# A change to a kernel

A Trainium2 kernel in raw Bass. Each change is traced through the code before it is run; then its result is given, and at the end why.

## The inputs

From the reference program:

~~~python
D_MODEL = 1024
BATCH = 1
SEQ = 512
DEPTH = 1
PLE_DIM = 256
HEAD_DIM = 64
D_CONF = 3 * D_MODEL // 8
D_SHORT = 3 * D_MODEL // 8
D_POOL = D_MODEL - D_CONF - D_SHORT
D_IN = 2 * D_CONF + 3 * D_SHORT + D_POOL
IN_SPLITS = tuple(int(v) for v in np.cumsum([D_CONF, D_CONF, D_SHORT, D_SHORT, D_SHORT]))
CONF_KERNEL = 31
SHORT_KERNEL = 3
POOL_WINDOWS = (2, 4, 8, 16)
N_POOL_GROUPS = len(POOL_WINDOWS)
POOL_GROUP = D_POOL // N_POOL_GROUPS
N_EXPERTS = 32
TOP_K = 4
D_EXPERT = D_MODEL
SWIGLU_LIMIT = 7.0
SWIGLU_ALPHA = 1.702
MOE_BLOCK = 128
LN_EPS = 1e-5
DEEPNORM_ALPHA = float((2 * DEPTH) ** 0.25)
DEEPNORM_BETA = float((8 * DEPTH) ** -0.25)
ATTN_WIDTH = D_MODEL // 2
ATTN_HEADS = 8
ATTN_HEAD_DIM = ATTN_WIDTH // ATTN_HEADS
DILATED_PAIRS = ((128, 1), (512, 4), (2048, 16))
ATTN_BLOCK = 128
ROPE_THETA = 10000.0
HGRN_WIDTH = D_MODEL - ATTN_WIDTH
HGRN_EXPAND = 128
HGRN_HEADS = HGRN_WIDTH // HGRN_EXPAND
HGRN_CHUNK = 16
NORM_EPS = 1e-6
def setup_inputs(seed=0):
    out = dict(first_inputs(seed))
    for name, value in second_inputs(seed + 1).items():
        if name != "x":
            out[name + "_2"] = value
    return out
def setup_inputs(seed=0):
    import zlib
    import numpy as np
    out = dict(_drawn_inputs(seed))
    spreads = {}
    factors = {'conv_a_b': 2.698,
     'ln_a_b': 3.908,
     'router_b': 2.71,
     'b_gate_up': 7.932,
     'b_down': 5.238,
     'norm1_w_2': 4.296,
     'hgrn_norm_w_2': 6.846,
     'norm2_w_2': 13.47,
     'final_norm_w_2': 7.444}
    for name, (base, spread) in spreads.items():
        noise = np.random.default_rng([zlib.crc32(name.encode()), seed]).standard_normal(out[name].shape)
        drawn = base * np.exp(spread * noise) if base else spread * noise
        out[name] = __import__('jax').numpy.asarray(drawn.astype(out[name].dtype))
    for name, factor in factors.items():
        out[name] = (out[name] * factor).astype(out[name].dtype)
    return out
~~~

## The kernel

This version passes the check below. Parts that the changes do not touch are left out, as marked.

~~~python
from contextlib import ExitStack
import numpy as np
import concourse.bass as bass
from concourse import mybir
ALU = mybir.AluOpType
ACT = mybir.ActivationFunctionType
AX = mybir.AxisListType
F32 = mybir.dt.float32
F32R = mybir.dt.float32r
I32 = mybir.dt.int32
U32 = mybir.dt.uint32
P = 128
S = 512
D = 1024
KT = D // P
TT = S // P
# ... lines 17 to 31 left out
BLOCKS = (S * TOPK + E * (CAP - 1)) // CAP
TABLE = BLOCKS + 4
LEAST_BLOCKS = -(-S * TOPK // CAP)
MAX_PER_EXPERT = -(-S // CAP)
META = 64
NB_META = 57
META_T = META - 1
META_LAST = META - 2
CHUNKS = 2
ROUNDS = 3
GU_PIECES = 8
PIECES = 12
# ... lines 44 to 49 stand in the diff
HEADS = 8
DH = 64
SCALE = DH ** -0.5
HG_HEADS = 4
LEVELS = 9
AHEAD = 4
TILE_LEVELS = 7
VT_STEPS = [3 * KT, 3 * KT + 4, 4 * KT] + [4 * KT + (3 * n + 1) // 2 for n in range(1, 22)] + [8 * KT] * 9
VT_ORDER = [(g, k) for g in range(4) for k in range(KT)] \
    + [(g, k) for half in range(2) for g in (4, 5) for k in range(4 * half, 4 * half + 4)] \
    + [(g, k) for g in (6, 7) for k in range(KT)]
VT_DONE = [next(u for u in range(HEADS * TT) if VT_STEPS[u + 1] > VT_ORDER.index((g, KT - 1))) for g in range(3, 8)]
# ... lines 62 to 66 left out
CH = 4096
HW = CH // 2
# ... lines 69 to 76 left out
AT_ROW = [q * S - P * (q * (q - 1) // 2) for q in range(TT + 1)]
AT_HEAD = AT_ROW[TT]
FFN_HALVES = FFN_T + FFN_T // 2
FRAW = 3
FPAIRS = 3
# ... lines 82 to 101 left out
def build(nc, a):
    ctx = ExitStack()
    with ctx:
        def sb(name, shape, dt=F32):
            return ctx.enter_context(nc.sbuf_tensor(name, shape, dt))
        def sem(name):
            return ctx.enter_context(nc.semaphore(name))
        parts = [CH, CH, CH, CH, 2 * CH]
        with ExitStack() as alias:
            ring_r = [alias.enter_context(nc.sbuf_tensor(f"ring_r{n}", [P, w], F32R)) for n, w in enumerate(parts)]
# ... lines 112 to 114 left out
        room = sb("room", [P, 24576])
# ... lines 116 to 126 left out
        bank = [ctx.enter_context(nc.psum_tensor(f"bank{i}", [P, 512], F32)) for i in range(8)]
        def v(at, n):
            return room[:, at:at + n]
        def vr(at, n):
            return room_r[:, at:at + n]
        def ring_at(at, n, of=None):
            q = min(at // CH, 4)
            return (ring if of is None else of)[q][:, at - q * CH:at - q * CH + n]
        def slot(n):
            return ring_at(n * CH, CH)
# ... lines 137 to 141 left out
        before = cst[:, 2 * P:3 * P]
        xT = v(0, KT * S).rearrange("p (k t) -> p k t", k=KT)
        x_hi = ring_at(5 * CH, KT * S, ring_r).rearrange("p (k t) -> p k t", k=KT)
        x_lo = ring_at(4 * CH, KT * S, ring_r).rearrange("p (k t) -> p k t", k=KT)
        zw_raw = [None, slot(1), slot(3), slot(0), ring_at(CH, KT * P)]
        zw_lo = [None, ring_at(CH, CH, ring_r), ring_at(3 * CH, CH, ring_r), ring_at(0, CH, ring_r), ring_at(CH, KT * P, ring_r)]
        zw_hi = [None, ring_at(2 * CH, CH, ring_r), vr(20480, CH), vr(0, CH), ring_at(CH + KT * P, KT * P, ring_r)]
# ... lines 149 to 154 left out
        invcnt = v(17036, 2 * S).rearrange("p (i t) -> p i t", i=2)
        pwin = v(18060, 2 * PP).rearrange("p (i t) -> p i t", i=2)
        mu_a = v(19116, S)
        rs_a = v(19628, S)
        AV, AG, CG, BV, BG, PL = [0, 2, 4], [1, 3, 5], [6, 8, 10], [7, 9, 11], [14, 15, 16], [12, 13]
        mixT = [z[:, j, :] for j in AV + BG + PL]
        SPLIT = [0, 1, 2, 6, 7]
        mixT_hi = {k: vr(n * S, S) for n, k in enumerate(SPLIT)}
        mixT_lo = {k: vr(4096 + (AV + BG + PL)[k] * S, S) for k in SPLIT}
        WO_ROWS = [slice(6 * 512, 8 * 512), slice(0, 3 * 512)]
        wo_raw = [slot(2), slot(3)]
        wo_hi = [ring_at(n * CH, CH, ring_r) for n in range(2)]
        wo_lo = [ring_at(n * CH, CH, ring_r) for n in (2, 3)]
# ... lines 168 to 173 stand in the diff
        bdn = v(11264, D)
        GT = v(9216, S)
        oh = v(9728, TT * TOPK * E).rearrange("p (i k e) -> p i k e", i=TT, k=TOPK)
        ohw = v(10240, TT * TOPK * E).rearrange("p (i k e) -> p i k e", i=TT, k=TOPK)
        mask = v(10752, TT * E).rearrange("p (i e) -> p i e", i=TT)
        gmat = v(10880, TT * E).rearrange("p (i e) -> p i e", i=TT)
        pos = v(11008, TT * E).rearrange("p (i e) -> p i e", i=TT)
        logit = v(11136, TT * E).rearrange("p (i e) -> p i e", i=TT)
        cmp_be = v(4096, NB_META * E)
        plet = v(6656, S)
        lgT = v(6016, S)
        braw = v(20480, 4 * 512)
        bias_tab = vr(12288, 4 * 512)
        sel_cur = vr(7680, P)
        spare_cols = vr(0, 4 * KT * P).rearrange("p (k s) -> p k s", k=4 * KT)[:, :, CAP:P]
        sel_all = v(7808, NB_META)
        xg = v(4096, D)
        xT_hi = vr(0, KT * P).rearrange("p (k s) -> p k s", k=KT)
        xT_lo = vr(1024, KT * P).rearrange("p (k s) -> p k s", k=KT)
# ... lines 193 to 195 left out
        actT_hi = vr(2048, KT * P).rearrange("p (k s) -> p k s", k=KT)
        actT_lo = vr(3072, KT * P).rearrange("p (k s) -> p k s", k=KT)
        y_sb = v(8192, D)
        raw_w = [ring_at(n * HW, HW) for n in range(PIECES)]
        w_lo = [ring_at(n * HW, HW, ring_r) for n in range(PIECES)]
        w_hi = [vr(at, HW) for at in (20480, 22528, 14336, 9216)]
# ... lines 202 to 221 left out
        uT_hi = vr(0, KT * S).rearrange("p (k t) -> p k t", k=KT)
        uT_lo = [ring_at(4 * CH + HG_HEADS * AT_HEAD + n * S, S, ring_r) for n in range(6)] \
            + [ring_at(3 * CH + n * S, S, ring_r) for n in (0, 7)]
# ... lines 225 to 235 left out
        AT = ring_at(4 * CH, HG_HEADS * AT_HEAD)
        c2 = slot(3)
# ... lines 238 to 244 left out
        mixed_lo = [rowvec_r[:, k * S:(k + 1) * S] for k in range(4)] + [vr(k * S, S) for k in range(HG_HEADS)]
        mixed_hi = [vr(15616, S), ring_at(3 * CH + 7 * S, S, ring_r), None, None] + [vr(8192 + k * S, S) for k in range(HG_HEADS)]
        hg_lo, hg_hi = (vr(at, HG_HEADS * S).rearrange("p (h t) -> p h t", h=HG_HEADS) for at in (0, 8192))
        wo_rows = [slice(0, 2 * S), slice(4 * S, 8 * S)]
        wo2_raw = [slot(2), slot(1)]
        wo2_lo = [ring_at(n * CH, CH, ring_r) for n in (2, 1)]
        wo2_hi = [[vr(2048 + n * 1024, 2 * S), vr(4096 + n * 2048, 4 * S)] for n in range(2)]
# ... lines 252 to 258 left out
        un2 = ring_at(4 * CH, CH).rearrange("p (i d) -> p i d", i=TT)
        u2T_hi = vr(0, KT * S).rearrange("p (k t) -> p k t", k=KT)
        u2T_lo = vr(20480, KT * S).rearrange("p (k t) -> p k t", k=KT)
        p_hi = [ring_at(n * CH, HW, ring_r) for n in range(RING2)]
        p_raw = [ring_at(n * CH + HW, HW) for n in range(RING2)]
        p_lo = [ring_at(n * CH + HW, HW, ring_r) for n in range(RING2)]
        fraw_w = [ring_at(n * HW, HW) for n in (0, 1, 6)]
        fpair = [ring_at(n * CH, CH, ring_r) for n in (5, 1, 2)]
        f_hi = [q[:, 0:HW] for q in fpair]
        f_lo = [q[:, HW:CH] for q in fpair]
        kt_hi, kt_lo = (ring_at(at, 4 * S, ring_r).rearrange("p (k t) -> p k t", k=4) for at in (4 * CH, 4 * CH + HW))
# ... lines 270 to 275 left out
        names = """xT_in consts_in xtok_in start_in ln_rows_in late_in table_zeroed h_out scattered y_out z_ready z_evac
            pads_ready conv_ready sq_ready mean_ready var_ready std_ready ln_a_ready sgl_ready pool_in_ready
            pool_ready short_ready zhi_done zlo_done lgT_ready pool_out_ready mixT_ready mix_ready mix_evac v1_ready s1_ready hn_ready hT_done_a
            hT_done_v hnT_ready h_ready router_ready mask_ready pos_ready e_ready ex_ready meta_ready dest_ready
            gm_ready gT_ready GT_ready pleg_ready plep_ready ple_parts ple_evac bdn_ready bdn_done idx_in sum_begun
# ... lines 281 to 290 left out
        raw_in = [sem(f"raw_in{n}") for n in range(PIECES)]
# ... lines 292 to 297 left out
        def chunk_cols(n):
            return {4: KT * P, 9: 2 * D}.get(n, CH)
        def chunk(eng, n):
            q = PRE_SLOT[n]
            eng.wait_ge(chunk_in[q], 16 * PRE_SLOT[0:n + 1].count(q))
            return slot(q)
        def after(b, s):
            return b * PIECES + (s + 1)
# ... lines 306 to 310 left out
        def at_cols(h, q, t, n):
            if t == q * P:
                at = (h * TT + q) * P
            else:
                at = HG_HEADS * S + h * (AT_HEAD - S) + AT_ROW[q] - q * P + t - (q + 1) * P
            return AT[:, at:at + n]
# ... lines 317 to 319 left out
        def out_rows(eng, n):
            q = 2 - n
            eng.wait_ge(chunk_in[q], 16 * (PRE_SLOT.count(q) + len(range(q, HALVES, RING2)) + 1))
            return slot(q).rearrange("p (k c) -> p k c", k=KT)
# ... lines 324 to 331 left out
        def _(sp):
            x_rows = a["xT"].rearrange("p (k t) -> p k t", k=KT)
            sp.dma_start(xT[:, 0:2, :], x_rows[:, 0:2, :]).then_inc(s["start_in"], 16)
            sp.dma_start(slot(0)[:, 0:CH // 4], a["wd"][0, :, 0:CH // 4]).then_inc(s["start_in"], 16)
            sp.dma_start(xT[:, 2:KT, :], x_rows[:, 2:KT, :]).then_inc(s["xT_in"], 16)
            sp.dma_start(slot(0)[:, CH // 4:CH // 2], a["wd"][0, :, CH // 4:CH // 2]).then_inc(s["xT_in"], 16)
            sp.dma_start(slot(0)[:, CH // 2:CH], a["wd"][0, :, CH // 2:CH]).then_inc(chunk_in[0], 16)
            for n in range(1, PRE):
                if n == 2:
                    sp.wait_ge(s["consts_in"], 16 * 9)
                if n in pre_used:
                    sp.wait_ge(s[pre_used[n][0]], pre_used[n][1])
                sp.dma_start(slot(PRE_SLOT[n])[:, 0:chunk_cols(n)], a["wd"][n, :, 0:chunk_cols(n)])\
                  .then_inc(chunk_in[PRE_SLOT[n]], 16)
            sp.wait_ge(s["meta_ready"], 3)
            T = sp.value_load(meta[0:1, META_T:META_T + 1], min_val=LEAST_BLOCKS, max_val=BLOCKS)
# ... lines 348 to 360 stand in the diff
            sp.wait_ge(s["h_ready"], 2 * TT)
            sp.dma_start(rowvec[:, 0:D], a["rows"][2:3, :].broadcast_to([P, D])).then_inc(s["ln_rows_in"], 16)
            sp.dma_start(rowvec[:, D:2 * D], a["rows"][3:4, :].broadcast_to([P, D])).then_inc(s["ln_rows_in"], 16)
            def more_loads(b):
                with sp.If(b[0] < T):
                    block_loads(b[0], False)
                    if b[1:]:
                        more_loads(b[1:])
            with sp.Fori(1, BLOCKS, ROUNDS) as b:
                more_loads([b + q for q in range(ROUNDS)])
            for n in range(HALVES):
                if n < RING2:
                    sp.wait_ge(s["used"], last * PIECES + (PLACE[2 * n + 1] + 1))
# ... lines 374 to 380 left out
                if n == 2:
                    sp.wait_ge(s["used"], last * PIECES + (PLACE[7] + 1))
# ... lines 383 to 385 left out
            for n in range(2):
                sp.wait_ge(s["vt_ready"], 4 + 4 * n)
                sp.dma_start(slot(2 - n), a["wo"][n]).then_inc(chunk_in[2 - n], 16)
            for f in range(FFN_HALVES):
                if f == 0:
                    sp.wait_ge(s["vt_ready"], 8)
                elif f == 2:
                    sp.wait_ge(s["sc_done"], HEADS * TT)
                    sp.wait_ge(s["oT_ready"], TT)
                elif f >= FRAW:
# ... lines 396 to 403 left out
            for n in range(2):
                part = slice(n * 512, (n + 1) * 512)
                sp.wait_ge(s["out_ready"], TT + n)
                sp.dma_start(a["out"][(TT - 1) * P:TT * P, part], outt[:, TT - 1, part]).then_inc(s["out_written"], 16)
            sp.wait_ge(s["out_written"], 16 * (TT + 1))
        @block.gpsimd
        def _(pool):
# ... lines 411 to 463 left out
            def block_pool(b, first):
# ... lines 465 to 467 left out
                if not first:
# ... lines 469 to 474 left out
            for i in range(TT):
                if i == TT - 1:
                    pool.wait_ge(s["pleg_ready"], 2 * TT)
# ... lines 478 to 491 left out
        def _(act):
# ... lines 493 to 502 left out
            def z_hi(c):
                chunk(act, c)
                act.activation(zw_hi[c], zw_raw[c], ACT.Copy).then_inc(s["zhi_done"], 1)
            act.wait_ge(s["xT_in"], 32)
            act.activation(x_hi[:, 0:KT // 2, :], xT[:, 0:KT // 2, :], ACT.Copy).then_inc(s["zhi_done"], 1)
            act.activation(x_hi[:, KT // 2:KT, :], xT[:, KT // 2:KT, :], ACT.Copy).then_inc(s["zhi_done"], 1)
            z_hi(1)
            for j in range(17):
# ... lines 511 to 514 left out
                act.activation(dst, bank[j % 4][:, :], ACT.Sigmoid if j in AG else ACT.Copy).then_inc(s["z_evac"], 1)
# ... lines 516 to 521 left out
            for rows in WO_ROWS:
                for n in range(2):
                    chunk(act, 5 + n)
                    act.activation(wo_hi[n][:, rows], wo_raw[n][:, rows], ACT.Copy).then_inc(s["zhi_done"], 1)
            def mix_hi(k):
                act.activation(mixT_hi[k], mixT[k], ACT.Copy).then_inc(s["zhi_done"], 1)
# ... lines 528 to 532 left out
            for i in range(2):
                act.wait_ge(s["pool_out_ready"], i + 1)
                act.activation(z[:, PL[i], :], bank[6 + i][:, :], ACT.Copy, scale=pcol("pool_scale", i))\
# ... lines 536 to 544 left out
                mix_hi(i)
            for i in range(TT):
                act.wait_ge(s["v1_ready"], i + 1)
                act.activation(rstd[:, i:i + 1], mva[:, i, 1:2], ACT.Sqrt, bias=eps_ln).then_inc(s["s1_ready"], 1)
            act.wait_ge(s["mix_ready"], 2 * TT)
            act.dma_start(pT, a["pT"].rearrange("p (k t) -> p k t", k=2)).then_inc(s["late_in"], 16)
            act.dma_start(bdn[0:E, :], a["bdn"]).then_inc(s["late_in"], 16)
            for k in range(0, KT, 2):
                act.wait_ge(s["hnT_ready"], k + 1)
                act.activation(hT[:, k, :], bank[k][:, :], ACT.Identity, bias=pcol("ln1_b", k), scale=pcol("ln1_g", k))\
                   .then_inc(s["hT_done_a"], 1)
            act.wait_ge(s["router_ready"], 1)
# ... lines 557 to 562 stand in the diff
                    act.wait_ge(s["used"], after(end, PIECES + s_ - 4))
                elif not first or s_ >= 8:
                    act.wait_ge(s["used"], after(b, s_ - 4))
                elif s_ == 0:
                    act.wait_ge(s["bias_split"], 1)
                elif s_ == 1:
                    act.wait_ge(s["ple_evac"], 2 * TT)
                elif s_ in (4, 5):
                    act.wait_ge(s["used"], s_ - 3)
                elif s_ == 6:
                    act.wait_ge(s["plep_ready"], 2 * TT)
                elif s_ == 7:
                    act.wait_ge(s["bdn_ready"], 2 * TT)
                act.activation(w_hi[s_ % PAIRS], raw_w[ORDER[s_]], ACT.Copy)\
                   .then_inc(s["hi_done"], counted(first or end is not None, s_))
            def ple_gate(g):
                act.wait_ge(s["pleg_ready"], g + 1)
# ... lines 580 to 583 left out
                act.activation(pproj[g % 4], bank[3 + g % 2][:, :], ACT.Copy).then_inc(s["ple_parts"], 1)
            act.wait_ge(s["h_ready"], 2 * TT)
            act.wait_ge(s["hnT_ready"], KT)
            def gathered_hi(b):
                act.wait_ge(s["xt_ready"], b + 1)
                for q in range(2):
                    ins = act.activation(xT_hi[:, 4 * q:4 * q + 4, 0:CAP],
                                         xt_bank(b, q)[:, 0:4 * CAP].rearrange("p (k s) -> p k s", k=4), ACT.Copy)
                ins.then_inc(s["x_hi"], 1)
            for g in range(2 * TT):
                if g == 2 * TT - 1:
                    act.wait_ge(s["pleg_ready"], 2 * TT)
# ... lines 596 to 599 left out
                if g == 2:
                    act.wait_ge(s["gT_ready"], 1)
                    act.activation(GT[0:E, :], bank[6][0:E, :], ACT.Copy).then_inc(s["GT_ready"], 1)
                if g == 1:
                    act.wait_ge(s["bias_one"], 1)
                    act.activation(bias_tab, braw, ACT.Copy).then_inc(s["bias_hi"], 1)
# ... lines 606 to 612 left out
            def turned_hi(b, c):
                act.wait_ge(s["turned"], b * CHUNKS + (c + 1))
                act.activation(actT_hi[:, 4 * c:4 * c + 4, 0:CAP],
                               bank[4 + c][:, 0:4 * CAP].rearrange("p (k s) -> p k s", k=4), ACT.Copy)\
                   .then_inc(s["act_hi"], 1)
            def outputs(b):
                act.wait_ge(s["used"], after(b + 1, 3))
                act.wait_ge(s["idx_kept"], b * 2 + 2)
                for n in range(2):
                    act.activation(y_sb[0:CAP, n * 512:(n + 1) * 512], bank[6 + n][0:CAP, :], ACT.Copy,
                                   scale=gate_cur[0:CAP, :]).then_inc(s["y_copied"], 1)
            def first_chunk(b, first=False):
                sigmoids(b, 0)
                split_hi(b, 9, first)
                split_hi(b, 10, first)
                turned_hi(b, 0)
                split_hi(b, 11, first)
# ... lines 630 to 633 left out
            def half_hi(h):
                half_in(act, h)
                act.activation(p_hi[h % RING2], p_raw[h % RING2], ACT.Copy).then_inc(s["fhi_done"], 1)
# ... lines 637 to 675 left out
            def normed(i):
                act.wait_ge(s["x2_ready"], X2_ROOT[i])
                act.activation(un[:, i, :], h2[:, i, :], ACT.Copy, scale=rstd[:, 4 + i:5 + i]).then_inc(s["un_ready"], 1)
# ... lines 679 to 688 left out
            for k in range(KT):
                act.wait_ge(s["unT_ready"], k + 1)
                act.activation(uT_hi[:, k, :], bank[k][:, :], ACT.Copy, scale=pcol("norm1", k)).then_inc(s["uT_done_a"], 1)
# ... lines 692 to 694 left out
            for j in range(20):
# ... lines 696 to 698 left out
                elif j < 8:
                    act.activation(hF[:, (j - 4) * S:(j - 3) * S], bank[j % 2][:, :], ACT.Sigmoid).then_inc(s["hsig_ready"], 1)
                elif j < 12:
                    act.activation(hG[:, j - 8, :], bank[j % 2][:, :], ACT.Sigmoid).then_inc(s["hsig_ready"], 1)
                else:
# ... lines 704 to 706 left out
                    act.activation(raw[:, m % 2, :], bank[j % 2][:, :], ACT.Copy).then_inc(s["p_evac"], 1)
# ... lines 708 to 713 left out
            def vt_out(g):
# ... lines 715 to 717 left out
                act.activation(v_tok[:, g, :] if g < 4 else i_tok[:, g - 4, :], bank[6 + g % 2][:, :], ACT.Copy)\
                   .then_inc(s["vt_evac"], 1)
            def probs_out(u):
# ... lines 721 to 724 left out
                act.activation(pTa[i], bank[2 + u % 2][:, 0:(i + 1) * P], ACT.Copy).then_inc(s["pt_evac"], 1)
            def head_out(h):
                act.wait_ge(s["pv_ready"], TT * (h + 1))
                lo = (h % 2) * DH
                act.activation(mix_att[lo:lo + DH, h // 2, :], bank[5][lo:lo + DH, :], ACT.Copy)\
                   .then_inc(s["pv_evac"], 1)
            def hgrn_evac(j):
# ... lines 732 to 734 left out
                act.activation(on[:, j, :], bank[6 + j % 2][:, :], ACT.Copy)
# ... lines 736 to 746 left out
            def wo_part_hi(q, n):
                out_rows(act, n)
                act.activation(wo2_hi[n][q], wo2_raw[n][:, wo_rows[q]], ACT.Copy).then_inc(s["fhi_done"], 1)
            def head_pair_hi(k):
                act.wait_ge(s["pv_evac"], 2 * k + 2)
                act.activation(mixed_hi[k], mixed[k], ACT.Copy).then_inc(s["fhi_done"], 1)
# ... lines 753 to 758 left out
            for u in range(HEADS * TT):
                h, i = divmod(u, TT)
# ... lines 761 to 775 left out
                elif u in WO_AT[2:4]:
# ... lines 777 to 784 left out
            for j in range(TT):
                act.wait_ge(s["hmix_ready"], j + 1)
                act.activation(hg_hi[:, :, j * P:(j + 1) * P], mix_hg[:, :, j * P:(j + 1) * P], ACT.Copy).then_inc(s["fhi_done"], 1)
            def ffn_hi(f):
# ... lines 789 to 791 left out
                elif f >= 1:
                    act.wait_ge(s["o2_ready"], 2 * TT)
                act.activation(f_hi[f % FPAIRS], fraw_w[f % FRAW], ACT.Copy).then_inc(s["fhi_done"], 1)
            def tile_hi(k):
# ... lines 796 to 798 left out
                act.activation(kt_hi[:, k % 4, :], fact[:, k, :], ACT.Copy).then_inc(s["kt_hi"], 1)
# ... lines 800 to 806 left out
            for k in range(KT):
                act.wait_ge(s["unT_ready"], KT + k + 1)
                act.activation(u2T_hi[:, k, :], bank[k][:, :], ACT.Copy, scale=pcol("norm2", k)).then_inc(s["u2T_hi"], 1)
# ... lines 810 to 840 left out
        def _(pe):
            def accumulate(out, pairs):
                n = len(pairs)
                for k, (lhsT, rhs) in enumerate(pairs):
                    ins = pe.matmul(out, lhsT, rhs, start=(k == 0), stop=(k == n - 1))
                return ins
            def product(out, x_hi, x_lo, w_hi, w_lo, start, stop):
                pe.matmul(out, x_hi, w_hi, start=start, stop=False, skip_group_check=True)
                pe.matmul(out, x_hi, w_lo, start=False, stop=False, skip_group_check=True)
                return pe.matmul(out, x_lo, w_hi, start=False, stop=stop, skip_group_check=True)
            pe.wait_ge(s["start_in"], 32)
            w0 = slot(0).rearrange("p (q k c) -> p q k c", q=2, k=KT)
# ... lines 853 to 862 left out
            chunk(pe, 0)
            for j in range(2, 4):
                first_tile(j, range(KT)).then_inc(s["z_ready"], 1)
            def z_tile(j):
                c = j // 4
                pe.wait_ge(s["zlo_done"], 2 + c)
                pe.wait_ge(s["z_evac"], j - 3)
                hi, lo = (w[c].rearrange("p (k c) -> p k c", k=KT) for w in (zw_hi, zw_lo))
                at = (j % 4) * P
                for k in range(KT):
                    ins = product(bank[j % 4][:, :], hi[:, k, at:at + P], lo[:, k, at:at + P], x_hi[:, k, :], x_lo[:, k, :],
                                  k == 0, k == KT - 1)
                ins.then_inc(s["z_ready"], 1)
            def mix(g, tiles):
                i, n = divmod(g, 2)
                w = chunk(pe, 5 + n).rearrange("p (k c) -> p k c", k=KT)
# ... lines 879 to 886 left out
            accumulate(bank[4][:, :], [(ones, z[:, t, :]) for t in AV]).then_inc(s["asum_ready"], 1)
# ... lines 888 to 893 left out
            accumulate(bank[5][:, :], [(ones, z[:, t, :]) for t in AG]).then_inc(s["var_ready"], 1)
            mix(4, range(NC_T, 2 * NC_T))
            for i in range(2):
                pe.wait_ge(s["pool_in_ready"], i + 1)
                accumulate(bank[6 + i][:, :], [(poolw[:, i, :], z[:, PL[i], :])]).then_inc(s["pool_out_ready"], 1)
            pe.wait_ge(s["std_ready"], 1)
            mix(5, range(NC_T, 2 * NC_T))
            def mix_split(g, tiles):
                i, n = divmod(g, 2)
                hi, lo = (w[n].rearrange("p (k c) -> p k c", k=KT) for w in (wo_hi, wo_lo))
                for k in tiles:
                    ins = product(bank[g][:, :], mixT_hi[k][:, i * P:(i + 1) * P], mixT_lo[k][:, i * P:(i + 1) * P],
                                  hi[:, k, :], lo[:, k, :], False, k == NC_T - 1)
# ... lines 907 to 910 left out
            pe.wait_ge(s["zlo_done"], 10)
            for g in range(2 * TT):
                mix_split(g, range(2 * NC_T, KT))
            pe.wait_ge(s["zlo_done"], 15)
            for g in range(2 * TT):
                mix_split(g, range(NC_T)).then_inc(s["mix_ready"], 1)
            pe.wait_ge(s["mix_evac"], 2 * TT)
            for i in range(TT):
                pe.wait_ge(s["hn_ready"], i + 1)
                for k in range(KT):
                    ins = pe.transpose(bank[k][:, i * P:(i + 1) * P], hn[:, i, k * P:(k + 1) * P], ident)
                    if i == TT - 1:
                        ins.then_inc(s["hnT_ready"], 1)
            pe.wait_ge(s["hT_done_a"], KT // 2)
# ... lines 925 to 931 stand in the diff
                accumulate(bank[3 + g % 2][:, :],
# ... lines 933 to 944 stand in the diff
            pe.wait_ge(s["late_in"], 32)
            ple_proj(0)
            pe.wait_ge(s["lgT_ready"], 1)
            for i in range(TT):
                ins = pe.transpose(bank[7][:, i * E:(i + 1) * E], lgT[0:E, i * P:(i + 1) * P], ident[0:E, 0:E])
            ins.then_inc(s["router_ready"], 1)
            ple_gate(0)
            pe.wait_ge(s["mask_ready"], 1)
            for i in range(TT):
                accumulate(bank[5][:, i * E:(i + 1) * E],
                           [(ones, mask[:, j, :]) for j in range(i)] + [(before, mask[:, i, :])])
            accumulate(bank[5][:, TT * E:(TT + 1) * E], [(ones, mask[:, j, :]) for j in range(TT)])\
                .then_inc(s["pos_ready"], 1)
# ... lines 958 to 968 left out
            def bias_down(g):
                i, n = divmod(g, 2)
# ... lines 971 to 976 left out
                accumulate(bdn_bank(g)[:, :], [(GT[0:E, i * P:(i + 1) * P], bdn[0:E, n * 512:(n + 1) * 512])])\
# ... lines 978 to 1006 left out
            def gate_up(b, s_, first=False):
                i = ORDER[s_]
                c, at = divmod(i, 4)
                pe.wait_ge(s["lo_done"], after(b, s_))
                hi, lo = (w.rearrange("p (k h n) -> p k h n", k=2, h=2) for w in (w_hi[s_ % PAIRS], w_lo[i]))
                for q in range(2):
                    k = 2 * at + q
                    for h in range(2):
                        ins = product(bank[2 * c + h][:, :], xT_hi[:, k, :], xT_lo[:, k, :],
                                      hi[:, q, h, :], lo[:, q, h, :], False, k == KT - 1)
                        if k == KT - 1 and h == 0:
                            ins.then_inc(s["gate_done"], 1)
                ins.then_inc(s["used"], counted(first, s_))
            def down(b, s_, edge=False):
# ... lines 1021 to 1023 left out
                hi, lo = (w.rearrange("p (r c) -> p r c", r=2) for w in (w_hi[s_ % PAIRS], w_lo[i]))
                for r in range(2):
                    k = 2 * d + r
                    for n in range(2):
                        ins = product(bank[6 + n][:, :], actT_hi[:, k, :], actT_lo[:, k, :],
                                      hi[:, r, n * 512:(n + 1) * 512], lo[:, r, n * 512:(n + 1) * 512],
# ... lines 1030 to 1035 left out
            def block_pe(b, first):
# ... lines 1037 to 1039 left out
                gate_up(b, 0, first)
                gate_up(b, 1, first)
                if not first:
# ... lines 1043 to 1045 left out
                if first:
# ... lines 1047 to 1055 left out
                if not first:
# ... lines 1057 to 1101 left out
            def p_tile(j):
                pe.wait_ge(s["flo_done"], j // 2 + 1)
                hi, lo = (w[j // 2 % RING2].rearrange("p (k c) -> p k c", k=KT) for w in (p_hi, p_lo))
                if 2 <= j < 6:
                    pe.wait_ge(s["p_evac_v"], j - 1)
                elif 6 <= j < 10:
                    pe.wait_ge(s["hsig_ready"], j - 1)
                elif 10 <= j < 14:
                    pe.wait_ge(s["p_evac_v"], j - 5)
                elif j >= 14:
                    pe.wait_ge(s["p_evac"], j - 13)
                c = (j % 2) * P
                for k in range(KT):
                    if j == 0:
                        pe.wait_ge(s["uT_done_v"], k + 1)
                    ins = product(bank[j % 2][:, :], hi[:, k, c:c + P], lo[:, k, c:c + P], uT_hi[:, k, :], uT_lo[k],
                                  k == 0, k == KT - 1)
                ins.then_inc(s["p_ready"], 1)
            def level(n):
# ... lines 1121 to 1125 left out
                for h in range(HG_HEADS):
                    q0 = h * S
                    if n <= TILE_LEVELS:
                        for j in range(TT):
                            at = q0 + j * P
                            ins = pe.matmul(bank[2 + h][:, j * P:(j + 1) * P], hK[:, at:at + P], hQ[:, at:at + P],
                                            start=True, stop=True)
                    elif n == TILE_LEVELS + 1:
                        for j in range(2):
                            at = q0 + 2 * j * P
                            ins = pe.matmul(bank[2 + h][:, j * P:(j + 1) * P], hK[:, at:at + P],
                                            hQ[:, at + P:at + 2 * P], start=True, stop=True)
# ... lines 1138 to 1149 left out
            def vt_step(n):
# ... lines 1151 to 1153 left out
                hi, lo = (w[h % RING2].rearrange("p (k c) -> p k c", k=4)[:, k % 4, :] for w in (p_hi, p_lo))
# ... lines 1155 to 1157 left out
                ins = product(bank[6 + g % 2][:, :], uT_hi[:, k, i * P:(i + 1) * P], uT_lo[k][:, i * P:(i + 1) * P], hi, lo,
# ... lines 1159 to 1178 left out
            def scores(u):
                h, i = divmod(u, TT)
                lo = (h % 2) * DH
# ... lines 1182 to 1184 left out
                pe.matmul(bank[u % 2][:, 0:(i + 1) * P], qkT[lo:lo + DH, m, i * P:(i + 1) * P],
                          qkT[lo:lo + DH, 4 + m, 0:(i + 1) * P], start=True, stop=True).then_inc(s["sc_ready"], 1)
            def probs_T(u):
                h, i = divmod(u, TT)
# ... lines 1189 to 1194 left out
            def values(u):
                h, i = divmod(u, TT)
                lo = (h % 2) * DH
# ... lines 1198 to 1200 left out
                for j in range(i + 1):
                    ins = pe.matmul(bank[5][lo:lo + DH, i * P:(i + 1) * P], v_tok[:, j, h * DH:(h + 1) * DH],
                                    pTa[i][:, j * P:(j + 1) * P], start=(j == 0), stop=(j == i), skip_group_check=True)
                ins.then_inc(s["pv_ready"], 1)
            def w_out(g, first, last):
                i, n = divmod(g, 2)
                w = out_rows(pe, n)
                for k in range(first, last):
                    at = slice(i * P, (i + 1) * P)
                    if k in OUT_HI:
                        q, r = (0, k) if k < 4 else (1, k - 4)
                        pe.wait_ge(s["flo_done"], HALVES + (4 if k < 4 else WO_PARTS))
                        ins = product(bank[g][:, :], mixed_hi[k][:, at], mixed_lo[k][:, at], wo2_hi[n][q][:, r * S:(r + 1) * S],
                                      wo2_lo[n][:, k * S:(k + 1) * S], k == 0, k == KT - 1)
                    else:
                        ins = pe.matmul(bank[g][:, :], mixed[k][:, at], w[:, k, :], start=False, stop=False, skip_group_check=True)
# ... lines 1217 to 1262 left out
            for f in range(FFN_T):
# ... lines 1264 to 1266 left out
                hi, lo = (w[f % FPAIRS].rearrange("p (k c) -> p k c", k=KT) for w in (f_hi, f_lo))
                for n in range(2):
                    for k in range(KT):
                        if f == 0 and n == 0:
                            pe.wait_ge(s["u2T_lo"], k + 1)
                        ins = product(bank[2 * (f % 2) + n][:, :], hi[:, k, n * P:(n + 1) * P], lo[:, k, n * P:(n + 1) * P],
# ... lines 1273 to 1275 left out
            def ffn_down(c, i, n):
                f = FFN_T + c
                hi, lo = (w[f % FPAIRS].rearrange("p (r c) -> p r c", r=2) for w in (f_hi, f_lo))
                for r in range(2):
                    k = 2 * c + r
                    ins = product(bank[2 * i + n][:, :], kt_hi[:, k % 4, i * P:(i + 1) * P],
                                  kt_lo[:, k % 4, i * P:(i + 1) * P], hi[:, r, n * 512:(n + 1) * 512],
                                  lo[:, r, n * 512:(n + 1) * 512], k == 0, k == FFN_T - 1)
# ... lines 1284 to 1305 left out
        def _(dve):
            step = Steps(dve, s["dve_steps"])
            def z_lo(c):
                dve.wait_ge(s["zhi_done"], 2 + c)
                dve.tensor_tensor(zw_lo[c], zw_raw[c], zw_hi[c].bitcast(F32), ALU.subtract).then_inc(s["zlo_done"], 1)
            for q in range(2):
                half = slice(q * KT // 2, (q + 1) * KT // 2)
                dve.wait_ge(s["zhi_done"], q + 1)
                dve.tensor_tensor(x_lo[:, half, :], xT[:, half, :], x_hi[:, half, :].bitcast(F32), ALU.subtract)\
                   .then_inc(s["zlo_done"], 1)
            z_lo(1)
            def shifted_sum(out, buf, lo, shift, hi=P):
                return dve.tensor_tensor(out[lo:hi], buf[lo:hi, POOL_PAD:PP], buf[lo:hi, POOL_PAD - shift:PP - shift],
# ... lines 1319 to 1356 left out
            for i in range(NC_T):
                dve.tensor_tensor(z[:, AV[i], :], z[:, AV[i], :], mu_a, ALU.subtract).then_inc(s["mean_ready"], 1)
            for i in range(2):
# ... lines 1360 to 1369 left out
                dve.tensor_tensor(dst, dst, src[:, POOL_PAD:PP], ALU.subtract).then_inc(s["pool_in_ready"], 1)
            def wo_low(rows, n, ready):
                dve.wait_ge(s["zhi_done"], ready)
                dve.tensor_tensor(wo_lo[n][:, rows], wo_raw[n][:, rows], wo_hi[n][:, rows].bitcast(F32), ALU.subtract)\
                   .then_inc(s["zlo_done"], 1)
            def mix_lo(k, ready):
                dve.wait_ge(s["zhi_done"], ready)
                dve.tensor_tensor(mixT_lo[k], mixT[k], mixT_hi[k].bitcast(F32), ALU.subtract).then_inc(s["zlo_done"], 1)
# ... lines 1378 to 1400 left out
            for i in range(TT):
                for n in range(2):
                    g = 2 * i + n
                    dve.wait_ge(s["mix_ready"], g + 1)
                    part = hn[:, i, n * 512:(n + 1) * 512]
                    dve.scalar_tensor_tensor(part, part, ALPHA, bank[g][:, :], ALU.mult, ALU.add)\
# ... lines 1407 to 1411 left out
                dve.tensor_scalar(hn[:, i, :], hn[:, i, :], mva[:, i, 0:1], rstd[:, i:i + 1], ALU.subtract, ALU.mult)\
                   .then_inc(s["hn_ready"], 1)
            for k in range(1, KT, 2):
                dve.wait_ge(s["hnT_ready"], k + 1)
                dve.tensor_scalar(hT[:, k, :], bank[k][:, :], pcol("ln1_g", k), pcol("ln1_b", k), ALU.mult, ALU.add)\
                   .then_inc(s["hT_done_v"], 1)
# ... lines 1418 to 1427 left out
            dve.tensor_tensor(gate[:, :, :], mv8[:, :, 0:TOPK], mv8[:, :, 0:1].broadcast_to([P, TT, TOPK]), ALU.subtract)\
# ... lines 1429 to 1445 left out
            step(dve.tensor_tensor(first_slot, end, nblk, ALU.subtract))
# ... lines 1447 to 1455 left out
            step(dve.tensor_scalar(whole, whole, 12582912.0, None, ALU.subtract))
            step(dve.tensor_scalar(whole, whole, float(1 - CAP * TABLE), None, ALU.mult))
            step(dve.scalar_tensor_tensor(destf[:, :], destf[:, :], float(TABLE), whole, ALU.mult, ALU.add))
            dve.tensor_copy(dest[:, :], destf[:, :]).then_inc(s["dest_ready"], 1)
            be = cmp_be.rearrange("p (b e) -> p b e", e=E)
            step(dve.tensor_tensor(be, end.unsqueeze(1).broadcast_to([P, NB_META, E]),
                                   blockid[:, 0:NB_META].unsqueeze(2).broadcast_to([P, NB_META, E]), ALU.is_le))
            step(dve.tensor_reduce(metaf[:, 0:NB_META], be, AX.X, ALU.add))
            step(dve.tensor_scalar(metaf[:, 0:NB_META], metaf[:, 0:NB_META], float(E - 1), None, ALU.min))
            step(dve.tensor_scalar(sel_all, metaf[:, 0:NB_META], pcol("expert"), None, ALU.is_equal))
            dve.tensor_copy(meta[0:1, 0:NB_META], metaf[0:1, 0:NB_META]).then_inc(s["meta_ready"], 1)
            step(dve.tensor_scalar(metaf[0:1, META_LAST:META_LAST + 1], end[0:1, E - 1:E], -1.0, None, ALU.add))
# ... lines 1468 to 1473 stand in the diff
            def split_lo(b, s_, edge=False):
                i = ORDER[s_]
                dve.wait_ge(s["hi_done"], after(b, s_))
                dve.tensor_tensor(w_lo[i], raw_w[i], w_hi[s_ % PAIRS].bitcast(F32), ALU.subtract)\
                   .then_inc(s["lo_done"], counted(edge, s_))
            dve.wait_ge(s["h_out"], 16 * TT)
            def gathered_lo(b):
                dve.wait_ge(s["x_hi"], b + 1)
                for q in range(2):
                    ins = dve.tensor_tensor(xT_lo[:, 4 * q:4 * q + 4, 0:CAP],
                                            xt_bank(b, q)[:, 0:4 * CAP].rearrange("p (k s) -> p k s", k=4),
# ... lines 1485 to 1491 stand in the diff
                dve.wait_ge(s["ple_evac"], g + 1)
                dve.wait_ge(s["h_ready"], 2 * i + 2)
                step(dve.scalar_tensor_tensor(part, part, ALPHA, plet, ALU.mult, ALU.add))
            def biased(g):
                part = acc[:, g // 2, g % 2 * 512:(g % 2 + 1) * 512]
                dve.wait_ge(s["bdn_ready"], g + 1)
                dve.tensor_tensor(part, part, bdn_bank(g)[:, :], ALU.add).then_inc(s["bdn_done"], 1)
            for g in range(4):
                gated(g)
            for g in range(4, 2 * TT):
                if g == 2 * TT - 1:
                    gathered_lo(0)
# ... lines 1504 to 1511 left out
            def turned_lo(b, c):
                dve.wait_ge(s["act_hi"], b * CHUNKS + (c + 1))
                dve.tensor_tensor(actT_lo[:, 4 * c:4 * c + 4, 0:CAP],
                                  bank[4 + c][:, 0:4 * CAP].rearrange("p (k s) -> p k s", k=4),
                                  actT_hi[:, 4 * c:4 * c + 4, 0:CAP].bitcast(F32), ALU.subtract)\
# ... lines 1517 to 1526 left out
            def first_chunk(b, first=False):
                activations(b, 0)
                split_lo(b, 9, first)
                split_lo(b, 10, first)
                turned_lo(b, 0)
                split_lo(b, 11, first)
# ... lines 1533 to 1561 left out
            def combine(i):
# ... lines 1563 to 1570 left out
                for q in range(2):
                    part = slice(q * 512, (q + 1) * 512)
                    ins = dve.scalar_tensor_tensor(acc[:, i, part], bank[2 * i + q][:, :], mva[:, i, 0:1], rowvec[:, part],
                                                   ALU.subtract, ALU.mult)
# ... lines 1575 to 1588 left out
            def half_lo(h):
                dve.wait_ge(s["fhi_done"], h + 1)
                dve.tensor_tensor(p_lo[h % RING2], p_raw[h % RING2], p_hi[h % RING2].bitcast(F32), ALU.subtract)\
# ... lines 1592 to 1611 left out
            for k in range(KT):
                dve.wait_ge(s["uT_done_a"], k + 1)
                dve.scalar_tensor_tensor(uT_lo[k], bank[k][:, :], pcol("norm1", k), uT_hi[:, k, :].bitcast(F32),
                                         ALU.mult, ALU.subtract).then_inc(s["uT_done_v"], 1)
# ... lines 1616 to 1620 left out
            step(dve.tensor_tensor(e0, l0, top, ALU.subtract))
            dve.tensor_tensor(e1, l1, top, ALU.subtract).then_inc(s["lb_ready"], 1)
# ... lines 1623 to 1627 left out
            for j in range(4):
                part = hQ[:, j * S:(j + 1) * S]
                dve.wait_ge(s["hsig_ready"], j + 1)
                dve.tensor_tensor(part, part, bank[j % 2][:, :], ALU.mult).then_inc(s["p_evac_v"], 1)
# ... lines 1632 to 1634 left out
            for j in range(4):
                part = hF[:, j * S:(j + 1) * S]
                dve.wait_ge(s["hsig_ready"], 5 + j)
                step(dve.tensor_scalar(part, part, lb1[:, j:j + 1], lb[:, j:j + 1], ALU.mult, ALU.add))
                ins = dve.tensor_scalar(hK[:, j * S:(j + 1) * S], part, -1.0, 1.0, ALU.mult, ALU.add)
# ... lines 1640 to 1651 left out
            for n in range(LEVELS + 1):
# ... lines 1653 to 1657 left out
                elif n < LEVELS:
# ... lines 1659 to 1670 left out
                for h in range(HG_HEADS):
# ... lines 1672 to 1676 left out
                    elif n == TILE_LEVELS + 1:
# ... lines 1678 to 1707 left out
            def wo_part_lo(q, n, part):
                dve.wait_ge(s["fhi_done"], HALVES + part)
                dve.tensor_tensor(wo2_lo[n][:, wo_rows[q]], wo2_raw[n][:, wo_rows[q]], wo2_hi[n][q].bitcast(F32), ALU.subtract)\
                   .then_inc(s["flo_done"], 1)
            def head_pair_lo(k, part):
                dve.wait_ge(s["fhi_done"], HALVES + part)
                dve.tensor_tensor(mixed_lo[k], mixed[k], mixed_hi[k].bitcast(F32), ALU.subtract).then_inc(s["flo_done"], 1)
# ... lines 1715 to 1719 left out
            for u in range(HEADS * TT):
# ... lines 1721 to 1728 left out
                elif u - 1 in WO_AT[2:4]:
# ... lines 1730 to 1732 left out
            for q in range(2):
                part = on[:, 2 * q:2 * q + 2, :].rearrange("p j (h c) -> p (j h) c", h=HG_HEADS)
                dve.tensor_tensor(part, part, hms[:, 8 * q:8 * q + 8].unsqueeze(2).broadcast_to([P, 8, P]), ALU.mult)\
# ... lines 1736 to 1738 left out
            def hmix_lo(j):
                part = slice(j * P, (j + 1) * P)
                dve.wait_ge(s["fhi_done"], HALVES + 7 + j)
                dve.tensor_tensor(hg_lo[:, :, part], mix_hg[:, :, part], hg_hi[:, :, part].bitcast(F32), ALU.subtract)\
# ... lines 1743 to 1750 left out
            def ffn_lo(f):
                dve.wait_ge(s["fhi_done"], HALVES + WO_PARTS + f + 1)
                dve.tensor_tensor(f_lo[f % FPAIRS], fraw_w[f % FRAW], f_hi[f % FPAIRS].bitcast(F32), ALU.subtract)\
                   .then_inc(s["flo_done"], 1)
            def tile_lo(k):
                dve.wait_ge(s["kt_hi"], k + 1)
                dve.tensor_tensor(kt_lo[:, k % 4, :], fact[:, k, :], kt_hi[:, k % 4, :].bitcast(F32), ALU.subtract)\
                   .then_inc(s["kt_lo"], 1)
            ffn_lo(0)
            for i in range(TT):
                for n in range(2):
                    g = 2 * i + n
                    dve.wait_ge(s["o2_ready"], g + 1)
                    part = h2[:, i, n * 512:(n + 1) * 512]
                    dve.tensor_tensor(part, part, bank[g][:, :], ALU.add).then_inc(s["h3_ready"], 1)
# ... lines 1766 to 1768 left out
            for k in range(KT):
                dve.wait_ge(s["u2T_hi"], k + 1)
                dve.scalar_tensor_tensor(u2T_lo[:, k, :], bank[k][:, :], pcol("norm2", k), u2T_hi[:, k, :].bitcast(F32),
                                         ALU.mult, ALU.subtract).then_inc(s["u2T_lo"], 1)
# ... lines 1773 to 1788 left out
            def added(i, n):
                part = h2[:, i, n * 512:(n + 1) * 512]
                dve.tensor_tensor(part, part, bank[2 * i + n][:, :], ALU.add).then_inc(s["h3_ready"], 1)
            def scaled(i, part):
                dve.scalar_tensor_tensor(outt[:, i, part], h2[:, i, part], rstd[:, 4 + i:5 + i], rowvec[:, part], ALU.mult, ALU.mult)\
                   .then_inc(s["out_ready"], 1)
            for i in range(TT - 1):
# ... lines 1796 to 1800 left out
                scaled(i, slice(0, D))
# ... lines 1802 to 1810 left out
            for n in range(2):
                scaled(i, slice(n * 512, (n + 1) * 512))
# ... lines 1813 to 1844 left out
def kernel(**inputs):
# ... lines 1846 to 1854 left out
    def pack(chunks):
        out = np.zeros((len(chunks), P, CH), np.float32)
# ... lines 1857 to 1870 left out
    gu = gu.transpose(0, 5, 1, 3, 2, 4, 6).reshape(E, GU_PIECES, P, HW)
    dn = x["w_down"][0].reshape(E, 4, 2, P, D).transpose(0, 1, 3, 2, 4).reshape(E, 4, P, HW)
# ... lines 1873 to 1877 left out
    arrays["wp"] = np.stack([cols(w2, [a + q, a + q + 1]) for a in (12, 16, 24, 0, 4) for q in (0, 2)]
                            + [w[:, q * HW:(q + 1) * HW] for w in vi for q in range(2)])
# ... lines 1880 to 1890 left out
    for g in range(4):
        lo = (g % 2) * 64
        poolw[g // 2, lo:lo + 64, lo:lo + 64] = x["pool_w"][0, g]
# ... lines 1894 to 1914 left out
~~~

## The check

Each version is built for the chip and then run in the instruction-level simulator with its race detector on. The run must end, and the outputs must be finite and agree with the reference within bounds. A version can fail by a data race, a semaphore race, a deadlock, NaN or inf, wrong values, a read of memory that it has not written, or a refusal by the build. The simulator fills memory that was never written with NaN and refuses most reads of bytes that still belong to an earlier tile. The race detector takes semaphore waits and drains, with what follows from them, as order. Queue order serves between TensorE's matmuls and transposes, except in the row-tile case below; on another engine it does not order a compute instruction's write after an earlier compute instruction's read, whatever the distance. It also counts as data races, when nothing orders them, two engines on one PSUM bank and 32-partition quadrant, reads included; two matmuls from different row tiles of one tiling mode into one bank and quadrant; and two Pool instructions in which different Q7 cores both read or both write the same 16 partitions, the cores being counted from each operand's start partition. A wait on an engine's compute instruction covers its earlier compute instructions. Most reads of SBUF or PSUM bytes last written under another tensor's name are refused, padding included.

## Change 1, to the kernel above

~~~diff
--- before.py
+++ after.py
@@ -44,6 +44,7 @@
 ORDER = [0, 1, 10, 11, 2, 3, 4, 5, 6, 7, 8, 9]
 PLACE = [ORDER.index(i) for i in range(PIECES)]
 PAIRS = 4
+FIRST_LOADS = [0, 1, 7, 10, 11, 2, 3, 4, 5, 8, 9, 6]
 X2_FIRST = [1, 3, 6, 8]
 X2_SECOND = [2, 5, 9, 10]
 X2_ROOT = [4, 7]
@@ -168,6 +169,11 @@
         hn = v(20480, TT * D).rearrange("p (i d) -> p i d", i=TT)
         acc = v(16384, TT * D).rearrange("p (i d) -> p i d", i=TT)
         hT = v(0, KT * S).rearrange("p (k t) -> p k t", k=KT)
+        hT_hi = ring_at(2 * CH, KT * S, ring_r).rearrange("p (k t) -> p k t", k=KT)
+        hT_lo = vr(0, KT * S).rearrange("p (k t) -> p k t", k=KT)
+        pg_raw = slot(4)
+        pg_hi = ring_at(CH, CH, ring_r)
+        pg_lo = ring_at(4 * CH, CH, ring_r)
         pT = v(15360, 2 * S).rearrange("p (k t) -> p k t", k=2)
         sgate = [v(22528 + n * S, S) for n in range(4)]
         pproj = [v(14336, S), v(14848, S), v(8192, S), v(8704, S)]
@@ -348,13 +354,15 @@
             last = sp.value_load(meta[0:1, META_LAST:META_LAST + 1], min_val=LEAST_BLOCKS - 1, max_val=BLOCKS - 1)
             def block_loads(b, first):
                 expert = sp.value_load(meta[0:1, bass.ts(b, 1)], min_val=0, max_val=E - 1)
-                for i in range(PIECES):
+                for i in FIRST_LOADS if first else range(PIECES):
                     if not first:
                         sp.wait_ge(s["used"], after(b, PLACE[i]) if i >= 10 else after(b - 1, PLACE[i]))
+                    elif i == 10:
+                        sp.wait_ge(s["pleg_ready"], TT)
+                    elif i == 2:
+                        sp.wait_ge(s["pleg_ready"], 2 * TT)
                     elif i == 6:
                         sp.wait_ge(s["plep_ready"], 2 * TT)
-                    elif i == 8:
-                        sp.wait_ge(s["pleg_ready"], 2 * TT)
                     sp.dma_start(raw_w[i], a["wmoe"][bass.ts(expert, 1), i].rearrange("o p n -> (o p) n"))\
                       .then_inc(raw_in[i], 16)
             block_loads(0, True)
@@ -557,6 +565,13 @@
             act.activation(lgT[0:E, :], bank[0][0:E, :], ACT.Copy).then_inc(s["lgT_ready"], 1)
             act.wait_ge(s["e_ready"], 1)
             act.activation(gate[:, :, :], gate[:, :, :], ACT.Exp).then_inc(s["ex_ready"], 1)
+            act.wait_ge(s["hT_done_v"], KT // 2)
+            act.wait_ge(s["hT_done_a"], KT // 2)
+            for q in range(2):
+                part = slice(4 * q, 4 * q + 4)
+                act.activation(hT_hi[:, part, :], hT[:, part, :], ACT.Copy).then_inc(s["zhi_done"], 1)
+            chunk(act, 8)
+            act.activation(pg_hi, pg_raw, ACT.Copy).then_inc(s["zhi_done"], 1)
             def split_hi(b, s_, first=False, end=None):
                 landed(act, b, s_)
                 if end is not None:
@@ -925,7 +940,7 @@
             pe.wait_ge(s["hT_done_v"], KT // 2)
             accumulate(bank[0][0:E, :], [(rw[:, k, :], hT[:, k, :]) for k in range(KT)]).then_inc(s["router_ready"], 1)
             def ple_proj(g):
-                i, n = divmod(g, 2)
+                n, i = divmod(g, TT)
                 w = chunk(pe, 9)[:, 0:2 * D].rearrange("p (k c) -> p k c", k=2)
                 if g >= 2:
                     pe.wait_ge(s["ple_parts"], g - 1)
@@ -933,12 +948,21 @@
                            [(pT[:, k, i * P:(i + 1) * P], w[:, k, n * 512:(n + 1) * 512]) for k in range(2)])\
                     .then_inc(s["plep_ready"], 1)
             def ple_gate(g):
-                i, n = divmod(g, 2)
-                w = chunk(pe, 7 + n).rearrange("p (k c) -> p k c", k=KT)
+                n, i = divmod(g, TT)
+                at = slice(i * P, (i + 1) * P)
                 if g == 2 * TT - 1:
                     pe.wait_ge(s["ple_parts"], g - 1)
-                accumulate(bank[1 + g % 2][:, :], [(hT[:, k, i * P:(i + 1) * P], w[:, k, :]) for k in range(KT)])\
-                    .then_inc(s["pleg_ready"], 1)
+                if n == 0:
+                    w = chunk(pe, 7).rearrange("p (k c) -> p k c", k=KT)
+                    accumulate(bank[1 + g % 2][:, :], [(hT[:, k, at], w[:, k, :]) for k in range(KT)])\
+                        .then_inc(s["pleg_ready"], 1)
+                    return
+                hi, lo = (w.rearrange("p (k c) -> p k c", k=KT) for w in (pg_hi, pg_lo))
+                pe.wait_ge(s["zlo_done"], 19)
+                for k in range(KT):
+                    ins = product(bank[1 + g % 2][:, :], hT_hi[:, k, at], hT_lo[:, k, at], hi[:, k, :], lo[:, k, :],
+                                  k == 0, k == KT - 1)
+                ins.then_inc(s["pleg_ready"], 1)
             def ple(g):
                 ple_proj(g)
                 ple_gate(g)
@@ -1468,6 +1492,13 @@
             dve.tensor_copy(meta[0:1, META_LAST:META_LAST + 1], metaf[0:1, META_LAST:META_LAST + 1])\
                .then_inc(s["meta_ready"], 1)
             dve.tensor_copy(meta[0:1, META_T:META], end[0:1, E - 1:E]).then_inc(s["meta_ready"], 1)
+            for q in range(2):
+                part = slice(4 * q, 4 * q + 4)
+                dve.wait_ge(s["zhi_done"], 16 + q)
+                dve.tensor_tensor(hT_lo[:, part, :], hT[:, part, :], hT_hi[:, part, :].bitcast(F32), ALU.subtract)\
+                   .then_inc(s["zlo_done"], 1)
+            dve.wait_ge(s["zhi_done"], 18)
+            dve.tensor_tensor(pg_lo, pg_raw, pg_hi.bitcast(F32), ALU.subtract).then_inc(s["zlo_done"], 1)
             dve.wait_ge(s["bias_hi"], 1)
             dve.tensor_tensor(bias_tab[E:2 * E, :], braw[E:2 * E, :], bias_tab[E:2 * E, :].bitcast(F32), ALU.subtract)\
                .then_inc(s["bias_split"], 1)
@@ -1485,7 +1516,7 @@
                                             xT_hi[:, 4 * q:4 * q + 4, 0:CAP].bitcast(F32), ALU.subtract)
                 ins.then_inc(s["x_lo"], 1)
             def gated(g):
-                i, n = divmod(g, 2)
+                n, i = divmod(g, TT)
                 part = acc[:, i, n * 512:(n + 1) * 512]
                 dve.wait_ge(s["ple_parts"], g + 1)
                 dve.tensor_tensor(plet, sgate[g % 4], pproj[g % 4], ALU.mult).then_inc(s["ple_evac"], 1)
~~~

### Trace

1. Hunks in order.
- `FIRST_LOADS`: order of the first block's loads.
- Views: `hT_hi` (slot 2, `ring_r`), `hT_lo` (room columns 0 to 4095, `room_r`), `pg_raw` (slot 4), `pg_hi` (slot 1, `ring_r`), `pg_lo` (slot 4, `ring_r`).
- SP `block_loads`: pieces 10 and 2 wait on `pleg_ready` at TT and 2*TT; the old wait at 8 goes.
- ACT: three copies into `hT_hi` and `pg_hi`, three `zhi_done` increments.
- PE `ple_proj` and `ple_gate`: g becomes n-major; gates 0 to 3 stay fp32, gates 4 to 7 use split products after `zlo_done` 19. Banks 1 to 4.
- DVE: three subtractions into `hT_lo` and `pg_lo`, three `zlo_done` increments.
- DVE `gated`: the same n-major index.

2. First loads. The list holds 0, 1, 7, 10, 11, 2, 3, 4, 5, 8, 9, 6: twelve distinct pieces, so each `raw_in` still receives one load. HW is half a slot. Pieces 0 and 1 fill slot 0, 2 and 3 slot 1 (`pg_hi`), 4 and 5 slot 2 (`hT_hi`), 6 and 7 slot 3, 8 and 9 slot 4 (`pg_lo`), 10 and 11 slot 5. Pieces 2 to 5, 8 and 9 are issued after `sp.wait_ge(s["pleg_ready"], 2 * TT)`, hence after the last split gate. The placement of chunks 7 and 9 rests on `PRE_SLOT`, which is left out; the waits suit chunk 7 in slot 5 and chunk 9 in the first half of slot 3. Slots 1 and 2 close on these waits.

3. Index change. With TT = 4, g = 0..7 gives (n,i) = (0,0),(0,1),(0,2),(0,3),(1,0)..(1,3). PE and DVE `gated` agree. `h_ready` at `2 * i + 2` for g = 3 is 8; the next printed wait of ACT before its PLE loop is also 8, so no early read follows. In `gated`, the tile uses `acc[:, i, n*512...]`, which matches the product on PE. Closed.

4. Are the new operands legal? The ACT copies write float32r from fp32 in SBUF, and the DVE subtractions read it back through `bitcast(F32)`. The pairs of `product` are float32r on both sides. `pg_lo` covers `pg_raw` element for element, and so does `hT_lo` cover `hT`. For identical start and step on input and output, the overlap that the Trainium skill warns of in the two-port mode (shifted source) does not arise; a two-tensor operation has no such mode anyway. Closed for the element-wise form itself.

5. `zhi_done` count. x gives 2, `z_hi` for c = 1..4 gives 4 (`zw_hi` has four entries), the two `WO_ROWS` times two n give 4, and `SPLIT` gives 5: total 15. New increments reach 16, 17, 18. DVE waits on `16 + q` and then 18. These agree.

6. `zlo_done` count. Each of the above has one low part: x 2, z 4, wo 4, mix 5. PE's printed waits fit: `2 + c` for z; 10 = 6 + 2 wo parts + 2 mix tiles (k = 6, 7); 15 = 10 + 2 + 3. The new low parts bring 16, 17 and, for `pg_lo`, 18. But PE has `pe.wait_ge(s["zlo_done"], 19)`. Does some other line give the nineteenth? None printed does; the calls in lines 1378 to 1400 are left out, but the helpers `wo_low` and `mix_lo` pair one to one with the high parts counted in step 5. On the printed counts the wait for gate 4 is never met, since later DVE work (`gated(4)`) needs gate 4 itself. This would be a hang, reached at g = 4 if the count holds.

7. The in-place `hT_lo`. `hT = v(0, KT * S)` and `hT_lo = vr(0, KT * S)` name the same room columns. Who still reads `hT`? The router matmuls, ACT's `hT_hi` copies, DVE's own subtractions, and PE gates 0 to 3: `accumulate(bank[1 + g % 2][:, :], [(hT[:, k, at], w[:, k, :]) ...])`. The writer is DVE with `dve.wait_ge(s["zhi_done"], 16 + q)`.
The router reads are ordered: DVE's routing results come from `router_ready`. ACT's reads are ordered by `zhi_done`. The DVE's own half q is read and written by one instruction.

8. Gates 1 to 3. Does any wait put them before the DVE write? After `meta_ready`, the DVE waits only on `zhi_done`. ACT raises that after `e_ready`, `hT_done_v` and `hT_done_a`; none counts PLE gates. `pos_ready` on PE comes after gate 0 only, so gate 0 is covered through the routing chain.
Now take g = 2. `ple_proj(2)` has `if g >= 2: pe.wait_ge(s["ple_parts"], g - 1)`, so it needs `ple_parts` at 1. The ACT instructions that raise `ple_parts` sit in functions called after the new copies: the loop `for g in range(2 * TT)` follows `act.wait_ge(s["h_ready"], 2 * TT)`. So ACT issues `hT_hi` before the first evacuation, and gate 2 follows that evacuation if `ple(2)` calls the projection first, as `ple` is printed.
Thus gate 2 reads `hT` after ACT has released the DVE to overwrite it. A hidden DVE wait before the metadata that covered gate 3 would have to go through the ACT evacuation; none of the printed lines does so.

9. Neither side of that pair has an order. Gate 3 reads all eight k of `hT` for tokens 384 to 511 while the DVE may write either half. If DVE goes first, PE sees the low residue instead of `hT`, and moreover bytes last written under `room_r` read through `room`. If PE goes first, the DVE's write after read has no semaphore behind it. The engines are independent processors that synchronize only through semaphores, as the Trainium skill's architecture page states. The conflict therefore exists on every schedule, whether or not the numbers are spoilt.

10. Remaining places. PSUM: gates alternate banks 1 and 2, projections 3 and 4, as before, and the split gate writes the same bank as the plain one, so evacuation waits keep their meaning; `g == 2 * TT - 1` retains its `ple_parts` wait. `pg_hi` in slot 1 takes the bytes of `wo_hi[1]`, last read in the mix, and ACT comes after `hT_done`, which follows `mix_evac`. `hT_hi` in slot 2 takes those of `wo_lo[0]` by the same chain. `chunk(act, 8)` orders the load of `pg_raw` before ACT, and DVE through `zhi_done` 18. These close.

11. Weighing. Two faults: the unordered overwrite of `hT` by `hT_lo` against gates 1 to 3, and the wait of 19 where 18 increments are counted. The overwrite is met earlier, at gates that precede the gate 4 wait, and is unordered on every schedule. The hang ranks second. The refused read through the other name is a schedule-dependent form of the first. A data race on room columns 0 to 4095 is the forecast.

Verdict before the run: it fails with a data race (chance of passing: 4 in 100).

### Result

The version read memory that it had not written, or went out of bounds.

~~~text
RuntimeError: Attempt to read data for sbuf tensor room (id: 18) accessed memory that's potentially conflicting with
  - room_r (line 113, 
~~~

## Trying a fix

Steps 7 to 9 found this: the message's `room` is the name under which `ple_gate` reads `hT` on PE, and `room_r`, line 113, the name of `hT_lo`. The message is cut. A repair that keeps `hT_lo` in place must hold the DVE until gate 3; step 6's wait of 19 also needs mending.

~~~diff
--- before.py
+++ after.py
@@ -959,5 +959,5 @@
                     return
                 hi, lo = (w.rearrange("p (k c) -> p k c", k=KT) for w in (pg_hi, pg_lo))
-                pe.wait_ge(s["zlo_done"], 19)
+                pe.wait_ge(s["bias_split"], 1)
                 for k in range(KT):
                     ins = product(bank[1 + g % 2][:, :], hT_hi[:, k, at], hT_lo[:, k, at], hi[:, k, :], lo[:, k, :],
@@ -1495,4 +1495,5 @@
             for q in range(2):
                 part = slice(4 * q, 4 * q + 4)
+                dve.wait_ge(s["pleg_ready"], TT)
                 dve.wait_ge(s["zhi_done"], 16 + q)
                 dve.tensor_tensor(hT_lo[:, part, :], hT[:, part, :], hT_hi[:, part, :].bitcast(F32), ALU.subtract)\
~~~

`pleg_ready` at TT puts all fp32 gates before the overwrite. Gate 3 needs `ple_parts` 2, likely raised before ACT needs newer DVE work. `bias_split` follows `pg_lo` on the DVE, so it covers all three low parts whatever the hidden `zlo_done` total, and its `bias_hi` comes from ACT at g = 1, before gate 4. The new risk is a cycle through the left-out PE or ACT calls, or a slot clash in `PRE_SLOT`; both look smaller than the chance of passing. Chance of passing: 77 in 100.

The patched version passed the check.

The pass bears out the forecast; the patched version was not run on a chip. The cut message names no engine and no bytes, and `room` is the name of other views too. That the plain gates are the readers follows from the printed code and from the DVE wait in the patch: the other hunk holds back gates 4 to 7, which read under `room_r` and `ring_r`. The patch cures the overwrite and keeps the split and the in-place `hT_lo`. It gives up overlap: all three DVE subtractions, `pg_lo` included, stand behind gate 3, and gate 4 also waits for the bias subtraction. No run tested either hunk alone, so the hang at `zlo_done` 19 is not proven, nor is it proven that this wait needed mending. The forecast's "likely" about ACT's order rests on left-out lines.

## Why change 1 failed

The rule that decides the case is the check's own: most reads of bytes last written under another tensor's name are refused. Before the change the columns of `hT` were also rewritten under `room_r`, among others by `xT_hi` and then `xT_lo`. ACT waits for `pleg_ready` at `2 * TT` at the last g of its loop, and DVE calls `gathered_lo(0)` at the same g, behind `x_hi`; the call of `gathered_hi(0)` is left out. The new `hT_lo` comes earlier and has no such wait. A chip could be harmed too (not run): engines synchronize only through semaphores, says the Trainium skill's architecture page, and a late gate multiplies the residue instead of `hT`.

The trace in hindsight. Steps 7 to 9 reached the cause; step 11 failed in choosing how it shows. It ranked "unordered" above the refused read, calling that "a schedule-dependent form of the first", without estimating the schedule. Step 8 held the evidence: gate 2 needs an ACT evacuation that follows three copies.

By the Trainium skill's rate of 0.833 ns per element, the second `hT_hi` copy (2048 elements) and `pg_hi` (4096) take over 5 µs after `zhi_done` 16. Each DVE subtraction of 2048 fp32 elements takes about 2.3 µs. Unless DVE is late from its routing work, it has written both halves, about 4.6 µs, before gate 2, and the read is then refused on the spot. That work is not timed here: DVE does it after the `gate` subtraction that ACT's `Exp` reads, and ACT's copies do not wait for it. If it makes DVE late, gate 3 may be the read behind the write.

Step 6's second fault rests on the printed counts, 15 + 3 = 18 against a wait of 19; the left-out lines could hold one more increment. The run stopped at the message, so it does not settle this. The patched version avoids the count: `bias_split` is raised by a DVE compute instruction after `pg_lo`, and a wait on an engine's compute instruction covers its earlier compute instructions.

To carry over. When a split's low part is laid over its own source under another tensor name, list every remaining reader of the source and the wait that puts it before the overwrite. If one is unordered, estimate which side comes first, because a read behind the write can be refused under the other name, as this matmul's was.
